# A change to a kernel

A Trainium2 kernel in raw Bass. Each change is traced through the code before it is run; then its result is given, and at the end why.

## The inputs

From the reference program:

~~~python
D_MODEL = 1024
BATCH = 1
SEQ = 512
DEPTH = 2
D_MIX = D_MODEL
HG_HEADS = 4
HG_DK = 128
HG_DV = 128
HG_W = HG_HEADS * HG_DV
HG_CHUNK = 64
NSA_HEADS = 8
NSA_KV_HEADS = 2
NSA_DH = 64
NSA_G = NSA_HEADS // NSA_KV_HEADS
NSA_W = NSA_HEADS * NSA_DH
KV_W = NSA_KV_HEADS * NSA_DH
CMP_BLOCK = 32
CMP_STRIDE = 16
CMP_HIDDEN = 128
SLC_BLOCK = 64
SLC_TOPK = 16
SLC_Q_BLOCK = 64
WINDOW = 512
Q_BLOCK = 128
FORCE_SCORE = 1e4
ROPE_THETA = 500000.0
ROPE_DIM = NSA_DH // 4
PLE_DIM = 256
RMS_EPS = 1e-6
IN_SPLITS = (HG_W,) * 5 + (NSA_W,) + (KV_W,) * 6 + (3 * NSA_HEADS, NSA_W)
IN_COLS = 5 * HG_W + NSA_W + 6 * KV_W + 3 * NSA_HEADS + NSA_W
MEM_LEN = 256
CONV_WIDTH = 256
CONV_K = 3
RET_HEADS = 4
RET_QK_DIM = 64
RET_V_DIM = 128
RET_CHUNK = 128
RET_QK = RET_HEADS * RET_QK_DIM
RET_V = RET_HEADS * RET_V_DIM
ROPE_BASE = 10000.0
SG_GROUPS = 4
SG_GROUP_DIM = 64
SG_WIDTH = SG_GROUPS * SG_GROUP_DIM
SG_CHUNK = 128
N_BRANCH = 3
XA_HEADS = 4
XA_HEAD_DIM = D_MODEL // XA_HEADS
def setup_inputs(seed=0):
    out = dict(first_inputs(seed))
    for name, value in second_inputs(seed + 1).items():
        if name != "x":
            out[name + "_2"] = value
    return out
def setup_inputs(seed=0):
    import zlib
    import numpy as np
    out = dict(_drawn_inputs(seed))
    spreads = {}
    factors = {'hgrn_onorm_g': 3.812,
     'nsa_qnorm_g': 8.0,
     'nsa_knorm_g': 8.0,
     'cmp_pe': 4.693,
     'ple_norm_g': 4.327,
     'ret_gn_2': 7.25,
     'sg_ln_2': 8.0,
     'norm_xa_2': 8.0,
     'norm_mem_2': 8.0,
     'norm_ffn_2': 2.951,
     'final_norm_2': 2.854}
    for name, (base, spread) in spreads.items():
        noise = np.random.default_rng([zlib.crc32(name.encode()), seed]).standard_normal(out[name].shape)
        drawn = base * np.exp(spread * noise) if base else spread * noise
        out[name] = __import__('jax').numpy.asarray(drawn.astype(out[name].dtype))
    for name, factor in factors.items():
        out[name] = (out[name] * factor).astype(out[name].dtype)
    return out
~~~

## The kernel

This version passes the check below. Parts that the changes do not touch are left out, as marked.

~~~python
from contextlib import ExitStack
import numpy as np
import concourse.bass as bass
from concourse import mybir
F32 = mybir.dt.float32
F32R = mybir.dt.float32r
BF16 = mybir.dt.bfloat16
U8 = mybir.dt.uint8
ALU = mybir.AluOpType
ACT = mybir.ActivationFunctionType
AX = mybir.AxisListType.X
P = 128
# ... lines 13 to 20 left out
HG = 4
# ... lines 22 to 25 left out
NCMP = (T - 32) // 16 + 1
# ... lines 27 to 74 left out
    return [(w, 0, KD, c0 + P * i, P) for i in range(tiles)]
def tm_chunks(w, c0, cols, tiles=KD, step=2, k0=0):
    return [(w, k, min(step, k0 + tiles - k), c0, cols) for k in range(k0, k0 + tiles, step)]
class Signal:
    def __init__(self, sem, before, per):
        self.sem, self.before, self.per = sem, before, per
        self.made = self.seen = 0
    def up(self):
        self.made += 1
        return self.sem, 1
    def at(self, l, n):
        return self.sem, l * self.per + (self.before + n)
    def next(self, l):
        self.seen += 1
        return self.at(l, self.seen)
    def last(self, l):
        return self.at(l, self.made)
class Groups:
    def __init__(self, steps, groups_of, banks, filled, emptied):
        self.place, used, turn = {}, [0] * 8, {}
        for step in steps:
            for name, choice in groups_of(step):
                n = turn.get(choice, 0)
                turn[choice] = n + 1
                b = choice[n % len(choice)]
                self.place[name] = (b, used[b])
                used[b] += 1
        self.banks, self.f, self.e = banks, filled, emptied
    def ps(self, name):
        return self.banks[self.place[name][0]]
    def free(self, name, l):
        b, n = self.place[name]
        return self.e[b].at(l, n)
    def full(self, name):
        return self.f[self.place[name][0]].up()
    def filled(self, name, l):
        b, n = self.place[name]
        return self.f[b].at(l, n + 1)
    def empty(self, name):
        return self.e[self.place[name][0]].up()
    def evacuated(self, name, l):
        b, n = self.place[name]
        return self.e[b].at(l, n + 1)
ALL, LOW, HIGH = tuple(range(8)), (0, 1, 2, 3), (4, 5, 6, 7)
def merged_in(main, side, first):
    out, n = list(main[:first]), len(main) - first
    done = 0
    for i, step in enumerate(main[first:]):
        out.append(step)
        upto = -(-len(side) * (i + 1) // n)
        out += side[done:upto]
        done = upto
    return out
def fm(kind, w, c0, tiles):
    return [("fm", kind, i, s) for i, s in enumerate(fm_chunks(w, c0, tiles))]
def tm(kind, *a, **k):
    specs = tm_chunks(*a, **k)
    return [("tm", kind, i, len(specs), s) for i, s in enumerate(specs)]
HEADS = [TT // (qt + 1) for qt in range(TT)]
UNITS = [(qt, g, br) for qt in range(TT) for g in range(NKV) for br in range(2)]
ROWS = [(u, i) for u, (qt, _, _) in enumerate(UNITS) for i in range(NG // HEADS[qt])]
TURNS = [(u, kt) for u, (qt, _, _) in enumerate(UNITS) for kt in range(qt + 1)]
P_ROWS, TURN_SLOTS, TURN_LEAD = 10, 3, 2
def rows_of(u):
    return [j for j, (v, _) in enumerate(ROWS) if v == u]
def attention_steps():
    out, t, j, scored, shared, compressed = [], 0, 0, [], [], []
    def product(t):
        u, kt = TURNS[t]
        qt, g, br = UNITS[u]
        after = [("c_val", qt, g), ("y_part", qt, g)] if br == 1 and kt == qt else []
# ... lines 146 to 152 stand in the diff
        slot = []
        u, kt = TURNS[t]
        qt, g, br = UNITS[u]
        turned = all(i in weighed for i in rows_of(u))
        if turned:
            slot += [("turn", t)]
            t += 1
            if qt and kt == 0 and (g, br) == (0, 0):
                compressed = compressed_steps(qt)
        slot += [("exp", i) for i in scored]
        weigh, shared, scored = shared, scored, []
        slot += [("recip", i) for i in weigh]
        for _ in range(2):
            if j < len(ROWS) and (j < P_ROWS or t > TURNS.index((ROWS[j - P_ROWS][0], UNITS[ROWS[j - P_ROWS][0]][0]))):
                v, i = ROWS[j]
                if scored and (UNITS[v][0], i) != (2, 3):
                    break
                slot += [("score", j)]
# ... lines 171 to 178 stand in the diff
            slot += product(t - 1 - TURN_LEAD)
        out += slot
    assert j == len(ROWS)
    return out, [product(t) for t in range(len(TURNS) - TURN_LEAD, len(TURNS))]
FILL = [("w_out", 0, HG, 256 * c, 256) for c in range(2)]
def place(steps, at, more, ahead=False):
    i = steps.index(at) + (not ahead)
    steps[i:i] = more
def steps_one():
    main = (tm("v", "w_in", 1024, 512) + tm("go", "w_in", 1536, 512) + tm("z", "w_in", 2048, 512)
            + tm("nq", "w_in", 2560, 512)
            + tm("ks", "w_in", 3328, 256) + tm("kw", "w_in", 3584, 280))
    side = []
    for h in range(HG):
        side += [("hg_prep", h), ("hg_same", h)]
        for lv in range(LEVELS):
            side += [("hg_level", h, lv)]
            side += [("z_gate", lv // 2)] if (h, lv) in ((2, 1), (2, 3)) else []
            side += [("z_exp", 2)] if (h, lv) == (2, 5) else []
        side += [("hg_kv", h)] + ([("z_gate", 2)] if h == HG - 1 else []) + [("hg_out", h)]
        side += {1: [("z_exp", 0), ("z_exp", 1)], 2: [("z_exp", 3)]}.get(h, [])
    hq = fm("hq", "w_in", 0, HG)
    low = [("fm_low", *x) for x in hq[:3]]
    s = low[:2] + [("turn_high", "mix")] + low[2:] + hq[:3] + [("sums", "mix")] + hq[3:] + [("rows", "mix")]
    hf = fm("hf", "w_in", 512, HG)
    early, late = ([(f"forget_{x}", hh) for hh in range(HG)] for x in ("early", "late"))
    s += hf[:2] + early[:1] + hf[2:3] + early[1:2] + late[:1] + hf[3:] + early[2:3] + late[1:2]
    s += main[:1] + early[3:] + late[2:3] + main[1:2] + late[3:]
    s += merged_in(main[2:], side, 2)
    for step, behind in ((("z_gate", 1), ("hg_kv", 2)), (("z_exp", 3), ("hg_level", 3, 1))):
        s.remove(step)
# ... lines 210 to 218 stand in the diff
    for gate, before in ((("nz_exp", 2), ("exp", 1)), (("nz_exp", 3), ("exp", 2)), (("nz_gate", 2), ("weigh", 1)), (("nz_gate", 3), ("weigh", 2))):
        main.insert(main.index(before), gate)
    out0 = tm("out0", "w_out", 0, 512, tiles=HG, k0=HG)
    out1, pg1 = tm("out1", "w_out", 512, 512), tm("pg1", "w_pg", 512, 512)
    place(main, ("score", 0), [("fill", 0, FILL[0])], ahead=True)
    place(main, ("score", 2), [("fill", 1)])
    place(main, ("turn", 2), [("fill_add", 0), ("fill_add", 1)], ahead=True)
    place(main, ("value", 33), [("fill", 2)])
    place(main, ("value", 35), [("fill_add", 2)])
    place(main, ("value", 36), [("fill", 3, FILL[1])])
    place(main, ("value", 37), [("fill_add", 3)])
    pp = [tm(f"pp{n}", "w_pp", 512 * n, 512, tiles=2) for n in range(2)]
    s += main + [("p_turn",)] + out1[:1] + last[0] + last[1] + out1[1:2] + out0
    s += out1[2:3] + [("turn_low", "ple")] + out1[3:] + pp[0] + [("turn_high", "ple"), ("sums", "ple")]
    s += tm("pg0", "w_pg", 0, 512) + pp[1] + pg1[:2] + [("turn_low", "mix")] + pg1[2:]
    return s
def followed(steps):
    out = list(steps)
    for i, (step, after) in enumerate(zip(steps, steps[1:])):
        if step[0] == "tm" and step[2] == step[3] - 1 and after[0] in ("hg_level", "hg_prep", "hg_same"):
            out[i:i + 2] = after, step
    return out
def sums_behind(steps):
    out = list(steps)
    i = next(i for i, step in enumerate(out) if step[:3] == ("tm", "nq", 3))
    j = next(j for j in range(i, len(out)) if out[j][0] == "hg_level")
    out.insert(j, out.pop(i))
    return out
HALVED_ONE = [("hq", i) for i in range(3)]
HALF = KD // 2
def turn_groups(step, rows_bank):
    if step[0] == "rows":
        return [(("rows", step[1]), rows_bank)]
    low, high = (LOW, HIGH) if step[1] == "ple" else (HIGH, LOW)
    if step[0] == "turn_low":
        return [((step[1], k), (low[k],)) for k in range(HALF)]
    return [((step[1], HALF + k), (high[k],)) for k in range(HALF)]
def groups_one(step):
    kind = step[0]
    if kind in ("turn_low", "turn_high", "rows"):
        return turn_groups(step, (0,))
    if kind == "fm_low" or kind == "fm" and step[1:3] not in HALVED_ONE:
        return [((step[-3], step[-2]), HIGH)]
    if kind == "tm":
        high = 4 * (step[1] in ("out1", "pp1"))
        return [((step[1], tt), (high + tt,)) for tt in range(TT)] if step[2] == 0 else []
    if kind == "hg_prep":
        return [(("kd", step[1]), HIGH)]
    if kind == "hg_same":
        return [(("A", step[1], LEVELS), HIGH)]
    if kind == "hg_level":
        return [(("A", step[1], step[2]), HIGH)] + ([(("kv", step[1]), HIGH)] if step[2] == KV_LEVEL else [])
    if kind == "hg_out":
        return [(("o", step[1]), HIGH)]
    if kind == "hg_turn":
        return [(("yT", step[1]), HIGH)]
    if kind == "p_turn":
        return [(("pT", k), HIGH) for k in range(PLE // P)]
    if kind == "q_norm":
        return [(("qn", n), HIGH) for n in range(NG)]
    if kind == "q_rope":
        return [(("qr", n), HIGH) for n in range(NG)]
    if kind == "k_turn":
        return [(("kT", g, br), HIGH) for g in range(NKV) for br in range(2)]
    if kind == "c_in":
        return ([(("pe",), HIGH)] if step[1] == 0 else []) + [(("ct", step[1], g), HIGH) for g in range(NKV)]
    if kind == "c_hid":
        return [(("ch", step[1]), (0,))] if step[2] == 0 else []
    if kind == "c_out":
        return [(("co",), HIGH)]
    if kind == "c_key":
# ... lines 290 to 303 left out
def pieces(spec):
    return (0, 1) if (spec[0] == "w_out" and spec[1] >= HG) or (spec[0] == "w_in" and spec[3] == 3864) else (None,)
# ... lines 306 to 373 left out
        return [(("ro", step[1]), HIGH)]
    if kind == "ret_turn":
        return [(("ybT", step[1]), HIGH)]
    if kind == "sg_w":
        return [(("ws",), HIGH)]
    if kind == "sg_mix":
        return [(("vm", tt), LOW) for tt in range(TT)]
    if kind == "sg_turn":
        return [(("ycT", k), LOW) for k in range(2)]
    if kind == "mg_turn":
        return [(("mT", tt, step[1]), ((HIGH, LOW)[step[1]][tt],)) for tt in range(TT)]
    if kind == "mem":
        return [(("mm", k), LOW) for k in range(KD)]
    if kind == "xatt":
        hh, qt = step[1:]
        return [(("xs", *divmod(u, TT)), (0, 1) if u < 12 else (2, 7, 0, 1)) for u in scored_in(hh * TT + qt)] + [(("xp", hh, qt), (4, 3))]
    if kind == "xfirst":
        return [(("xs", 0, u), (0, 1)) for u in range(2)]
    if kind == "xout":
        return [(("xo", step[1], i), (5, 6) if step[1] < XH - 1 else (0, 1)) for i in range(2)]
    return []
def build(nc, d, out, counts):
    made = []
    with ExitStack() as ctx:
        def sb(name, shape, dt=F32, where=ctx):
            return where.enter_context(nc.sbuf_tensor(name, shape, dt))
        def sem(name):
            return ctx.enter_context(nc.semaphore(name))
        raw = sb("raw", [P, SLOTS, SLOT])
        whi = sb("whi", [P, SLOTS, SLOT], F32R)
        wlo = sb("wlo", [P, SLOTS, SLOT], F32R)
        h = sb("h", [P, TT, D])
        xhi = sb("xhi", [P, KD, T], F32R)
        xlo = sb("xlo", [P, KD, T], F32R)
        ident = sb("ident", [P, P])
        eps = sb("eps", [P, 1])
        ones = sb("ones", [P, 1])
        mix_gains = sb("mix_gains", [P, 2 * DEPTH + 1, KD])
        ple_gains = sb("ple_gains", [P, DEPTH, KD])
        all_gains2 = sb("all_gains2", [P, DEPTH, 3, KD])
        gmix = sb("gmix", [P, KD])
        gple = sb("gple", [P, KD])
        zero = sb("zero", [P, 1])
        ss = sb("ss", [P, TT])
        rstd = sb("rstd", [P, TT])
        minus = sb("minus", [P, TT])
        squared = sb("squared", [P, TT])
        lnv = sb("lnv", [P, 32])
        et = sb("et", [P, 2, T])
        turned_at = nc.sbuf_base
        sq = sb("sq", [P, 2, T])
        tA, tB, tC, tD = (sb(f"t{c}", [P, T]) for c in "ABCD")
        diag = tD[:, :].rearrange("p (t q) -> p t q", t=TT)
        row = tD
        assert nc.sbuf_base == turned_at + TURN_SLOTS * 2 * T * 4
        Pt = nc.alloc_sbuf_tensor_at("Pt", [P, TURN_SLOTS, 2, T], F32R, offset=turned_at)
        banks = [ctx.enter_context(nc.psum_tensor(f"bank{b}", [P, 512], F32)) for b in range(8)]
        one = ExitStack()
        k1 = {n: sb("k1_" + n, [P, w], where=one) for n, w in d["w1"].items() if n not in ("ident", "causal")}
        identb = sb("identb", [P, P], BF16, one)
        causal = sb("causal", [P, P], BF16, one)
        masks = sb("masks", [P, LEVELS + 1, P], U8, one)
        lbraw = sb("lbraw", [P, 2, HG], where=one)
        lbt = sb("lbt", [P, DEPTH, 3, HG], where=one)
        lbs = sb("lbs", [P, 6, HG], where=one)
        lbc = sb("lbc", [P, 3, HG], where=one)
        onorm = sb("onorm", [P, P], where=one)
        qg = sb("qg", [P, DH], where=one)
        kg = sb("kg", [P, 3, DH], where=one)
        w2 = sb("w2", [P, 2, DH], where=one)
        pe_raw = sb("pe_raw", [P, P], where=one)
        qT = sb("qT", [P, HG, T], where=one)
        dE = sb("dE", [P, 2, T], where=one)
        Ql = sb("Ql", [P, 2, T], where=one)
        Kl = sb("Kl", [P, 2, T], where=one)
        At = sb("At", [P, 2, TT, P], where=one)
        decays_at = nc.sbuf_base
        decays = sb("decays", [P, 4, T], where=one)
        eB, kdx, qdec, kdec = (decays[:, i, :] for i in range(4))
        fx = (dE[:, 0, :], dE[:, 1, :], Kl[:, 0, :], Kl[:, 1, :])
        fa, fb, fc, ft = (tA[:, :], et[:, 0, :]), (tB[:, :], sq[:, 0, :]), (tC[:, :], sq[:, 1, :]), (Ql[:, 0, :], Ql[:, 1, :])
        chi1 = nc.alloc_sbuf_tensor_at("chi1", [P, 16, 2, NCMP], F32R, offset=decays_at)
        clo1 = nc.alloc_sbuf_tensor_at("clo1", [P, 16, 2, NCMP], F32R, offset=decays_at + 16 * 2 * NCMP * 4)
        kdt = tC[:, :].rearrange("p (c d) -> p c d", c=TT)
        ebl = sb("ebl", [P, 2, TT], where=one)
        S = tB[:, 0:(TT - 1) * P].rearrange("p (c d) -> p c d", c=TT - 1)
        ssh = sb("ssh", [P, TT], where=one)
        rsh = sb("rsh", [P, TT], where=one)
        kk = sb("kk", [P, TT, 2, P], where=one)
        vv = sb("vv", [P, TT, 2, P], where=one)
        nzs = sb("nzs", [P, TT, T], where=one)
        gts = sb("gts", [P, TT, 3, NH], where=one)
        ssq = sb("ssq", [P, TT, NH], where=one)
        rsq = sb("rsq", [P, TT, NH], where=one)
        ssk = sb("ssk", [P, 16], where=one)
        rsk = sb("rsk", [P, 16], where=one)
        peT = sb("peT", [P, 2, 16], where=one)
        ssc = sb("ssc", [32, 2], where=one)
        rsc = sb("rsc", [32, 2], where=one)
        mx = sb("mx", [P, NH], where=one)
        nm = sb("nm", [P, 4, HEADS[0]], where=one)
        sums = sb("sums", [P, 8, NG], where=one)
        coef = sb("coef", [P, 8, NG], where=one)
        sumc = sb("sumc", [P, NH], where=one)
        qTn = qT
        cin = dE[:, :, :].rearrange("p a t -> p (a t)")[:, 0:16 * 2 * NCMP].rearrange("p (j g c) -> p j g c", j=16, g=2)
        cs = eB[:, 0:NH * NCMP].rearrange("p (h c) -> p h c", h=NH)
        ce = kdx[:, 0:NH * NCMP].rearrange("p (h c) -> p h c", h=NH)
        pcT = et[0:32, :, :]
        hid = Ql[:, 0, 0:4 * NCMP].rearrange("p (w c) -> p w c", w=2)
        kcn = Ql[:, 1, 0:P].rearrange("p (g d) -> p g d", g=NKV)
        vc = eB[0:32, 256:256 + P].rearrange("p (g d) -> p g d", g=NKV)
        kcT = eB[:, 384:512]
        kvc = decays[:, :, :].rearrange("p i (w a d) -> p i w a d", a=2, d=DH)
        p_raw = kk[:, :, :, :].rearrange("p t b c -> p t (b c)")
        y = (qdec, kdec)
        with ExitStack() as early:
            bT = sb("bT", [P, HG, T], where=early)
            paired_at = nc.sbuf_base
            kT = sb("kT", [P, HG, T], where=early)
            ghg = sb("ghg", [P, TT, T], where=early)
            v = sb("v", [P, TT, T], where=early)
            q = sb("q", [P, TT, NG, NKV, DH], where=early)
        kk2 = nc.alloc_sbuf_tensor_at("kk2", [P, TT, 2, NKV, 2 * DH], F32, offset=paired_at)
        khh = sb("khh", [P, NKV, 2, T], F32R, one)
        qhl = sb("qhl", [P, NH, T], F32R, one)
        with ExitStack() as middle:
            chi0, clo0 = (sb(n, [P, 16, 2, NCMP], F32R, middle) for n in ("chi0", "clo0"))
        with ExitStack() as middle:
            kll = sb("kll", [P, NKV, 2, T], F32R, middle)
        pT = sb("pT", [P, 2, 2, T], F32R, one)
        vhi, vlo = (sb(n, [P, TT, 2, P], F32R, one) for n in ("vhi", "vlo"))
        def p_row(j):
            j %= P_ROWS
            if j >= 8:
                return vv[:, 2 * (j - 8):2 * (j - 8) + 2].rearrange("p t b c -> p (t b c)")
            t = (dE, Ql, Kl, At)[j // 2][:, j % 2]
            return t.rearrange("p c q -> p (c q)") if j // 2 == 3 else t
        def p_share(u, m):
            qt = UNITS[u][0]
            n = (qt + 1) * P
            i, w = divmod(m, HEADS[qt])
            return p_row(rows_of(u)[i])[:, w * n:(w + 1) * n]
        one.close()
        two = ExitStack()
        k2 = {n: sb("k2_" + n, [P, w], where=two) for n, w in d["w2"].items()}
        gains2 = sb("gains2", [P, 3, KD], where=two)
        gxa, gmem, gffn = (gains2[:, i, :] for i in range(3))
        convw = sb("convw", [P, 2, 3], where=two)
        sgb = sb("sgb", [P, SGG], where=two)
        ssm = sb("ssm", [P, 8], where=two)
        rsm = sb("rsm", [P, 8], where=two)
        mux = sb("mux", [P, TT], where=two)
        ssv = sb("ssv", [P, TT], where=two)
        rsv = sb("rsv", [P, TT], where=two)
        nmx = sb("nmx", [P, 4], where=two)
        sumx = sb("sumx", [P, 4], where=two)
        recx = sb("recx", [P, 4], where=two)
        mix = ExitStack()
        yaT = sb("yaT", [P, 2, 2, T], F32R, mix)
        ybT = sb("ybT", [P, 2, RH, T], F32R, mix)
        with ExitStack() as early:
            qp1, kp1, qx1 = (sb(n, [P, T], where=early) for n in ("qp1", "kp1", "qx1"))
        ycT = sb("ycT", [P, 2, 2, T], F32R, mix)
        mg = sb("mg", [P, TT, D], where=mix)
        qkr = mg[:, 0:2, :].rearrange("p a (b h d) -> p (a b) h d", b=2, d=RK)
        v2 = mg[:, 2:4, :].rearrange("p a (b n) -> p (a b) n", b=2)
        gg = sb("gg", [P, TT, T], where=mix)
        ga = sb("ga", [P, TT, T], where=mix)
        qp0, kp0, qx0 = (sb(n, [P, T], where=mix) for n in ("qp0", "kp0", "qx0"))
        qp, kp, qx = (qp0, qp1), (kp0, kp1), (qx0, qx1)
        ds = sb("ds", [P, T], where=mix)
        R = sb("R", [P, TT - 1, P], where=mix)
        wsT = sb("wsT", [P, SGG, P], where=mix)
        sgw = sb("sgw", [P, SGG, P], where=mix)
        cx = sb("cx", [P, 2, T], where=mix)
        zp = sb("zp", [P, 2, T + 2], where=mix)
        retgn = sb("retgn", [P, T], where=mix)
        sgln = sb("sgln", [P, 256], where=mix)
        mix.close()
        xat = ExitStack()
        mmT = sb("mmT", [P, 2, KD, MEM], F32R, xat)
        xoT = mmT[:, :, :, :].rearrange("p a (k b) m -> p a k (b m)", b=2)
        qx8 = sb("qx8", [P, 2, 4, T], F32R, xat)
        kx8 = sb("kx8", [P, 2, KD, MEM], F32R, xat)
        vx = sb("vx", [P, 2, MT, D], F32R, xat)
        Px = sb("Px", [P, 4, MEM], where=xat)
        with ExitStack() as early:
            mem = sb("mem", [P, MT, D], where=early)
        PxT = sb("PxT", [P, 2, 2, MT, T], F32R, xat)
        xat.close()
        ffn = ExitStack()
        gT = sb("gT", [P, 2, HALVES[0][1], T], F32R, ffn)
# ... lines 567 to 651 left out
        def tensor_one(pe, l):
# ... lines 653 to 740 left out
            def step_tm(step):
                kind, i = step[1], step[2]
                if kind == "nz":
# ... lines 744 to 755 left out
            def step_fill(step):
# ... lines 757 to 759 left out
                if tt == 0:
                    for c in range(2):
                        pe.wait_ge(*ring.split(l, number1[("fill", 3 * c, FILL[c])]))
                    pe.wait_ge(*G.evacuated(("yT", HG - 1), l))
                pe.wait_ge(*G.free(name, l))
                for c, s in enumerate(slots):
                    o = G.ps(name)[:, 256 * c:256 * (c + 1)]
                    for k in range(HG):
# ... lines 768 to 773 left out
                        mm = pe.matmul(o, b, wh, start=False, stop=(k == HG - 1))
# ... lines 775 to 827 left out
            def step_q_norm(step):
# ... lines 829 to 831 left out
            def step_q_rope(step):
# ... lines 833 to 835 left out
            def step_k_turn(step):
# ... lines 837 to 840 left out
            def step_c_in(step):
                w = step[1]
                if w == 0:
                    pe.wait_ge(params[0], l * PARAMS_ONE + PARAMS_ONE)
                    pe.wait_ge(*G.evacuated(("kc", TT - 1), l))
# ... lines 846 to 867 left out
            def step_c_out(step):
# ... lines 869 to 871 left out
                for w in range(2):
                    for g in range(NKV):
                        mm = pe.matmul(G.ps(("co",))[0:NCMP, (2 * w + g) * DH:(2 * w + g + 1) * DH],
                                       hid[:, w, g * NCMP:(g + 1) * NCMP], w2[:, w, :], start=True, stop=True)
# ... lines 876 to 942 left out
            table = {"fill": step_fill, "turn_low": step_turn_low, "turn_high": step_turn_high, "rows": step_rows, "fm_low": step_fm_low,
                     "fm": step_fm, "tm": step_tm, "p_turn": step_p_turn, "hg_prep": step_hg_prep,
                     "hg_level": step_hg_level, "hg_same": step_hg_same, "hg_out": step_hg_out, "hg_turn": step_hg_turn,
                     "q_norm": step_q_norm, "q_rope": step_q_rope, "k_turn": step_k_turn, "c_in": step_c_in,
# ... lines 947 to 951 left out
        def scalar_one(act, l):
# ... lines 953 to 980 left out
            def square_place():
                i = n_sq[0]
                n_sq[0] += 1
                act.wait_ge(*(sigs["ss"].at(l, i - 1) if i >= 2 else fg_t.at(l, HG)))
# ... lines 985 to 1049 left out
            def step_tm(step):
# ... lines 1051 to 1053 left out
                for tt in range(TT):
# ... lines 1055 to 1070 left out
                    elif kind == "nq":
                        act.wait_ge(*G.filled(name, l))
                        src = G.ps(name)[:, :].rearrange("p (g n d) -> p g n d", g=NKV, n=NG)
                        nc.scalar.activation(q[:, tt, :, 0, :], src[:, 0], ACT.Identity, scale=r)
                        nc.scalar.activation(q[:, tt, :, 1, :], src[:, 1], ACT.Identity, scale=r).then_inc(*G.empty(name))
                    elif kind == "kc":
                        act.wait_ge(*G.filled(name, l))
                        src = G.ps(name)[:, 0:256].rearrange("p (w d) -> p w d", d=DH)
                        nc.scalar.activation(kvc[:, tt, :, 0, :], src, ACT.Identity, scale=r)
                        nc.scalar.activation(kvc[:, tt, :, 1, :], src, ACT.Identity, scale=r).then_inc(*G.empty(name))
                    elif kind in ("ks", "kw"):
                        br = 0 if kind == "ks" else 1
                        act.wait_ge(*G.filled(name, l))
                        nc.scalar.activation(kk[:, tt, br, :], G.ps(name)[:, 0:P], ACT.Identity, scale=r)
                        ins = nc.scalar.activation(vv[:, tt, br, :], G.ps(name)[:, P:2 * P], ACT.Identity, scale=r)
                        if br:
                            ins = nc.scalar.activation(gts[:, tt].rearrange("p b h -> p (b h)"), G.ps(name)[:, 2 * P:2 * P + 24],
                                                       ACT.Exp, scale=minus_r)
                        ins.then_inc(*G.empty(name))
                if kind == "nq":
                    for tt in range(TT):
                        place = square_place()
                        act.wait_ge(*G.evacuated(("nq", tt), l))
                        nc.scalar.activation(place, q[:, tt].rearrange("p n g d -> p (n g d)"), ACT.Square).then_inc(*sigs["sq"].up())
                        sums_made[0] += 1
            def step_gate(step):
                gate((step[0].split("_")[0], step[1]), src=nzs[:, step[1], :])
            def level_decay(hh, lv):
                act.wait_ge(*d_ready.next(l))
                nc.scalar.activation(dE[:, lv % 2, :], dE[:, lv % 2, :], ACT.Exp).then_inc(*e_ready.up())
            def step_hg_prep(step):
                hh = step[1]
                if hh == 0:
                    chunk_decays(0)
                level_decay(hh, 0)
                copy_group(kdt[:, :, :].rearrange("p c d -> p (c d)"), ("kd", hh))
            def chunk_decays(hh):
                act.wait_ge(*b_ready.at(l, hh + 1))
                if hh:
                    act.wait_ge(*prep_done.at(l, hh))
                nc.scalar.activation(eB[:, :], bT[:, hh, :], ACT.Exp)
                for c in range(TT):
                    at = slice(c * P, (c + 1) * P)
                    nc.scalar.activation(kdx[:, at], bT[:, hh, at], ACT.Exp, scale=-1.0, bias=bT[:, hh, (c + 1) * P - 1:(c + 1) * P])
                nc.scalar.activation(ebl[:, hh % 2, :], bT[:, hh, P - 1::P], ACT.Exp).then_inc(*prep_exp.up())
            def step_hg_level(step):
                hh, lv = step[1:]
                if lv + 1 < LEVELS:
                    level_decay(hh, lv + 1)
                elif hh + 1 < HG:
                    chunk_decays(hh + 1)
            def step_hg_out(step):
                name = ("o", step[1])
                place = square_place()
                act.wait_ge(*G.filled(name, l))
                nc.scalar.activation(place, G.ps(name)[:, :], ACT.Square).then_inc(*sigs["sq"].up())
                sums_made[0] += 1
                root(rsh[:, :], ssh[:, :], P, TT, sums_made[0])
            def step_hg_turn(step):
                hi(xhi[:, step[1], :], ("yT", step[1]))
            def step_p_turn(step):
                for k in range(2):
                    hi(pT[:, 0, k, :], ("pT", k))
            def step_q_root(step):
                root(rsq[:, :, :].rearrange("p t h -> p (t h)"), ssq[:, :, :].rearrange("p t h -> p (t h)"), DH, 32, sums_made[0])
            def step_q_norm(step):
                for n in range(NG):
                    copy_group(qTn[:, n, :], ("qn", n))
            def step_q_rope(step):
                for n in range(NG):
# ... lines 1141 to 1147 stand in the diff
            def step_k_pair(step):
                act.wait_ge(*k_ready.next(l))
                for x in range(2):
                    ins = nc.scalar.copy(kk2[:, :, :, :, x * DH:(x + 1) * DH].rearrange("p t b g d -> p (t b g) d"),
                                         kk[:, :, :, :].rearrange("p t b (g d) -> p (t b g) d", g=NKV))
                ins.then_inc(*k_paired.up())
            def step_k_turn(step):
                for g in range(NKV):
                    for br in range(2):
                        hi(khh[:, g, br, :], ("kT", g, br))
                act.dma_start(p_raw, d["p"][bass.ds(l, 1)].rearrange("o b (t p) c -> p (o b t) c", p=P)).then_inc(p_loaded, 16)
            def step_c_in(step):
                w = step[1]
                if w == 0:
                    copy_group(peT[:, :, :].rearrange("p w j -> p (w j)"), ("pe",), G.ps(("pe",))[:, 0:32])
                act.wait_ge(*G.evacuated(("ct", w, 1), l))
                nc.scalar.copy((chi0, chi1)[w][:, :, :, :], cin).then_inc(*sigs["hi"].up())
            def step_c_hid(step):
                if step[2] == 1:
                    gate(("ch", step[1]), 2 * NCMP)
            def step_c_out(step):
                place = square_place()
                act.wait_ge(*G.filled(("co",), l))
                ps = G.ps(("co",))
                link(nc.scalar.activation(kcT, ident[:, :], ACT.Identity, scale=0.0))
                nc.scalar.copy(vc[0:NCMP].rearrange("p g d -> p (g d)"), ps[0:NCMP, P:2 * P])
                nc.scalar.activation(place[0:NCMP, 0:P], ps[0:NCMP, 0:P], ACT.Square).then_inc(*sigs["sq"].up())
                sums_made[0] += 1
                root(rsc[0:NCMP, :], ssc[0:NCMP, :], DH, 2, sums_made[0])
            def step_c_key(step):
                act.wait_ge(*G.filled(("ck",), l))
                nc.scalar.copy(kcT[0:DH, 0:NCMP], G.ps(("ck",))[0:DH, 0:NCMP])
                nc.scalar.copy(kcT[DH:P, DH:DH + NCMP], G.ps(("ck",))[DH:P, 0:NCMP]).then_inc(*G.empty(("ck",)))
            def step_c_exp(step):
                act.wait_ge(*cs_ready.next(l))
                nc.scalar.activation(ce, cs, ACT.Exp).then_inc(*ce_done.up())
            def step_c_turn(step):
                qt = step[1]
                if qt == 0:
                    act.wait_ge(*et_read[0].at(l, 2 * TT))
                for g in range(NKV):
                    copy_group(pcT[0:NCMP, g, :], ("cp", qt, g), G.ps(("cp", qt, g))[0:NCMP, :])
            def step_exp(step):
                j = step[1]
                u, i = ROWS[j]
                qt = UNITS[u][0]
                name, n, heads = ("s", j), (qt + 1) * P, HEADS[qt]
                if j == 8:
                    act.wait_ge(*vs_ready.at(l, 2))
                if j >= P_ROWS:
                    before = ROWS[j - P_ROWS][0]
                    act.wait_ge(*G.filled(("t", TURNS.index((before, UNITS[before][0]))), l))
                act.wait_ge(*nm_ready[0].next(l))
                for w in range(heads):
                    at = slice(w * n, (w + 1) * n)
                    ins = nc.scalar.activation(p_row(j)[:, at], G.ps(name)[:, at], ACT.Exp, bias=nm[:, j % 4, w:w + 1],
                                               accum_out=sums[:, u % 8, i * heads + w:i * heads + w + 1])
                ins.then_inc(*G.empty(name))
            def step_turn(step):
                t = step[1]
                if t >= TURN_SLOTS:
                    act.wait_ge(*v_done.at(l, t - TURN_SLOTS + 1))
                hi(Pt[:, t % TURN_SLOTS, 0, :], ("t", t))
            def step_y_part(step):
                qt, g = step[1:]
                if g == NKV - 1:
                    act.wait_ge(*G.evacuated(("o_a", qt, g), l))
                    nc.scalar.copy(xhi[:, HG:KD, qt * P:(qt + 1) * P], y[qt % 2].rearrange("p (n q) -> p n q", n=NG)).then_inc(*sigs["hi"].up())
            table = {"sums": step_sums, "z_exp": step_gate, "nz_exp": step_gate,
# ... lines 1217 to 1223 stand in the diff
                if step in number1:
                    high_part(act, l, chunks1, ring1, number1[step] + HIGH_LEAD)
                if step[0] in table:
                    table[step[0]](step)
        def vector_one(dve, l):
            G = G1
            tt_, ts, stt = nc.vector.tensor_tensor, nc.vector.tensor_scalar, nc.vector.scalar_tensor_tensor
            step_sig, hi_s, ex, sq_s, ss_s, rs = dve_step[0], hi_done[0], exp_done[0], sq_done[0], ss_done[0], rs_done[0]
            n_et, n_sq = [0], [0]
            def link(ins):
                ins.then_inc(*step_sig.up())
                dve.wait_ge(*step_sig.last(l))
            def et_place():
                i = n_et[0] % 2
                n_et[0] += 1
                dve.wait_ge(*ex.next(l))
                return et[:, i, :]
            def lo(dst, name, part, src=None, gain=None):
                dve.wait_ge(*hi_s.next(l))
                ps = G.ps(name)[:, :] if src is None else src
                if gain is None:
                    tt_(dst, ps, part.bitcast(F32), ALU.subtract).then_inc(*G.empty(name))
                else:
                    stt(dst, ps, gain, part.bitcast(F32), ALU.mult, ALU.subtract).then_inc(*G.empty(name))
            def turn_half(which, k0):
                gain = {"mix": gmix, "ple": gple}[which]
                for k in range(k0, k0 + HALF):
                    lo(xlo[:, k, :], (which, k), xhi[:, k, :], gain=gain[:, k:k + 1])
            def step_turn_low(step):
                if step[1] == "ple":
                    nc.vector.tensor_copy(gmix[:, :], mix_gains[:, bass.ds(l + 1, 1), :].rearrange("p a k -> p (a k)"))
                turn_half(step[1], 0)
            def step_turn_high(step):
                if step[1] == "mix":
                    nc.vector.tensor_copy(lbc[:, :, :], lbt[:, bass.ds(l, 1), :, :].rearrange("p a c h -> p (a c) h"))
                    nc.vector.tensor_copy(gple[:, :], ple_gains[:, bass.ds(l, 1), :].rearrange("p a k -> p (a k)"))
                turn_half(step[1], HALF)
            def step_sums(step):
                dve.wait_ge(*rs.next(l))
                if step[1] == "mix":
                    nc.vector.tensor_copy(diag, rstd[:, :].unsqueeze(2).to_broadcast([P, TT, P])).then_inc(*rep_ready[0].up())
                    link(tt_(squared[:, :], rstd[:, :], rstd[:, :], ALU.mult))
            def step_rows(step):
                name = ("rows", step[1])
                dve.wait_ge(*G.filled(name, l))
                nc.vector.tensor_copy(row[:, :], G.ps(name)[:, :]).then_inc(*G.empty(name))
                dve.wait_ge(*G.evacuated(name, l))
            def step_fm(step):
                if step[1] == "hq":
                    return
                name = step[1:3]
                dve.wait_ge(*G.filled(name, l))
                tt_(fx[step[2]], G.ps(name)[:, :], row[:, :], ALU.mult).then_inc(*G.empty(name))
            def step_forget_early(step):
                hh = step[1]
                x, a, b, c, t = fx[hh], fa[hh % 2], fb[hh % 2], fc[hh % 2], ft[hh % 2]
                c1, lowest, c1a = (lbc[:, i, hh:hh + 1] for i in range(3))
                dve.wait_ge(*G.evacuated(("hf", hh), l))
                dve.wait_ge(*fg_b.at(l, hh + 1))
                link(stt(a, x, 0.0, b, ALU.min, ALU.subtract))
                tt_(c, a, x, ALU.subtract).then_inc(*fg_k.up())
                ts(t, a, c1, lowest, ALU.add, ALU.max)
                link(ts(a, a, c1a, None, ALU.add))
                stt(a, a, -1.0, a, ALU.mult, ALU.min).then_inc(*fg_c.up())
            def step_forget_late(step):
                hh = step[1]
                t = ft[hh % 2]
                dve.wait_ge(*fg_d.at(l, hh + 1))
                tt_(t, t, fb[hh % 2], ALU.add).then_inc(*fg_t.up())
                dve.wait_ge(*fg_t.at(l, hh + 1))
                for c in range(TT):
# ... lines 1295 to 1297 left out
            def step_tm(step):
# ... lines 1299 to 1301 left out
                for tt in range(TT):
# ... lines 1303 to 1309 left out
                    elif kind == "nz":
# ... lines 1311 to 1325 left out
            def step_z_gate(step):
# ... lines 1327 to 1331 left out
                if tt == TT - 1:
                    dve.wait_ge(*G.evacuated(("o", HG - 1), l))
# ... lines 1334 to 1336 left out
                g3 = ghg[:, tt, :].rearrange("p (h d) -> p h d", h=HG)
                tt_(g3, g3, onorm[:, :].unsqueeze(1).to_broadcast([P, HG, P]), ALU.mult).then_inc(*z_gated.up())
# ... lines 1339 to 1396 left out
            def step_hg_out(step):
# ... lines 1398 to 1404 left out
                if hh + 1 < HG:
# ... lines 1406 to 1419 left out
            def step_q_norm(step):
# ... lines 1421 to 1438 left out
            def step_q_rope(step):
# ... lines 1440 to 1444 left out
            def step_k_turn(step):
# ... lines 1446 to 1448 left out
            def step_k_norm(step):
                g2 = gts[:, :, :, :].rearrange("p t b h -> p (t b h)")
                dve.wait_ge(*G.evacuated(("kw", TT - 1), l))
                link(ts(g2, g2, 1.0, None, ALU.add))
                link(nc.vector.reciprocal(g2, g2))
                k3 = kk[:, :, :, :].rearrange("p t b (g d) -> p (t b g) d", g=NKV)
                s3 = Kl[:, :, :].rearrange("p a (n d) -> p (a n) d", d=DH)
                link(tt_(s3, k3, k3, ALU.mult))
                nc.vector.tensor_reduce(ssk[:, :], s3, AX, ALU.add).then_inc(*ss_s.up())
                n_sq[0] += 1
                dve.wait_ge(*rs.next(l))
                link(tt_(k3, k3, rsk[:, :].unsqueeze(2).to_broadcast([P, 16, DH]), ALU.mult))
                for br in range(2):
                    kb = kk[:, :, br, :].rearrange("p t (g d) -> p t g d", g=NKV)
                    link(tt_(kb, kb, kg[:, 1 + br, :].unsqueeze(1).unsqueeze(1).to_broadcast([P, TT, NKV, DH]), ALU.mult))
                rotate(kk[:, :, :, :].rearrange("p t b (g d) -> p t (b g) d", g=NKV), 2 * NKV, k_ready)
            def step_c_in(step):
# ... lines 1466 to 1482 left out
            def step_c_hid(step):
                if step[2] == 1:
                    name = ("ch", step[1])
                    e = et_place()[:, 0:2 * NCMP]
                    tt_(hid[:, step[1], :], e, G.ps(name)[:, 0:2 * NCMP], ALU.mult).then_inc(*G.empty(name))
# ... lines 1488 to 1543 left out
            def step_y_part(step):
# ... lines 1545 to 1550 left out
                if g == NKV - 1:
                    dve.wait_ge(*hi_s.next(l))
                    tt_(xlo[:, HG:KD, at], by_head(y[qt % 2]), xhi[:, HG:KD, at].bitcast(F32), ALU.subtract).then_inc(*y_done.up())
# ... lines 1554 to 1560 left out
            table = {"fill_add": step_fill_add, "sums": step_sums, "z_gate": step_z_gate, "nz_gate": step_nz_gate,
                     "turn_low": step_turn_low, "turn_high": step_turn_high, "rows": step_rows, "fm": step_fm,
                     "forget_early": step_forget_early, "forget_late": step_forget_late, "tm": step_tm, "p_turn": step_p_turn, "hg_prep": step_hg_prep,
                     "hg_level": step_hg_level, "hg_kv": step_hg_kv, "hg_out": step_hg_out, "hg_turn": step_hg_turn,
                     "q_root": step_q_norm, "q_rot": step_q_rot, "q_rope": step_q_rope, "k_norm": step_k_norm, "k_turn": step_k_turn, "c_in": step_c_in,
                     "c_hid": step_c_hid, "c_out": step_c_out, "c_score": step_c_score, "c_weigh": step_c_weigh,
                     "score": step_score, "recip": step_recip, "weigh": step_weigh, "turn": step_turn, "y_part": step_y_part}
# ... lines 1568 to 2311 left out
        def weights(spec, l, g=None):
# ... lines 2313 to 2315 left out
            elif g is not None:
                r0 = HG * P + g * NG * DH + (k0 - HG) * DH
# ... lines 2318 to 2421 left out
        def _(dve):
# ... lines 2423 to 2437 left out
            tt_(e2, lbraw[:, :, :], big.unsqueeze(1).to_broadcast([P, 2, HG]), ALU.subtract).then_inc(made_ready, 1)
# ... lines 2439 to 2441 left out
            link(tt_(e2, e2, big.unsqueeze(1).to_broadcast([P, 2, HG]), ALU.mult))
# ... lines 2443 to 2551 left out
~~~

## The check

Each version is built for the chip and then run in the instruction-level simulator with its race detector on. The run must end, and the outputs must be finite and agree with the reference within bounds. A version can fail by a data race, a semaphore race, a deadlock, NaN or inf, wrong values, a read of memory that it has not written, or a refusal by the build. The simulator fills memory that was never written with NaN and refuses most reads of bytes that still belong to an earlier tile.

## Change 1, to the kernel above

~~~diff
--- before.py
+++ after.py
@@ -146,7 +146,7 @@
         return [("value", t)] + after
     def compressed_steps(qt):
         return [("c_score", qt), ("c_exp", qt), ("c_weigh", qt), None, ("c_turn", qt)]
-    weighed, sent = set(), set()
+    weighed, sent, late = set(), set(), set()
     while t < len(TURNS):
         if not out:
             compressed = compressed_steps(0)
@@ -171,8 +171,8 @@
                 scored += [j]
                 j += 1
         slot += [("weigh", i) for i in weigh]
-        weighed |= sent
-        sent = set(weigh)
+        weighed |= late
+        late, sent = sent, set(weigh)
         slot += compressed[:1] if compressed and compressed[0] else []
         compressed = compressed[1:]
         if turned and t > TURN_LEAD:
@@ -210,9 +210,9 @@
         place(s, behind, [step])
     kc, nz = tm("kc", "w_in", 3072, 256, step=4), tm("nz", "w_in", 3864, 512)
     hid = [[("c_hid", w, i, (f"cmp_w1_{w}", 8 * i, 8, 0, P)) for i in range(2)] for w in range(2)]
-    s += kc[:1] + [("q_root",)] + kc[1:] + nz[:1] + [("q_norm",), ("k_norm",), ("z_gate", 3)] + nz[1:2]
-    s += [("c_in", 0), ("k_pair",), ("c_in", 1)] + nz[2:] + [("hg_turn", h) for h in range(HG)] + [("nz_exp", 0)]
-    s += hid[0][:1] + [("nz_gate", 0), ("q_rot",)] + hid[0][1:] + [("k_turn",)] + hid[1][:1] + [("q_rope",)] + hid[1][1:]
+    s += kc[:1] + [("q_root",), ("k_root",)] + kc[1:] + [("q_norm",), ("k_norm",), ("z_gate", 3)] + nz[:1] + [("c_in", 0)] + nz[1:2]
+    s += [("k_pair",), ("c_in", 1)] + nz[2:3] + [("q_rot",)] + nz[3:] + [("hg_turn", h) for h in range(HG)] + [("nz_exp", 0)]
+    s += hid[0][:1] + [("nz_gate", 0), ("k_turn",)] + hid[0][1:] + [("q_rope",)] + hid[1]
     s += [("nz_exp", 1), ("c_out",), ("nz_gate", 1)]
     main, last = attention_steps()
     main.insert(1, ("c_key",))
@@ -1141,7 +1141,7 @@
                     act.wait_ge(*G.filled(("qr", n), l))
                     for g, part in enumerate(GROUP):
                         nc.scalar.copy(qhl[part, g * NG + n, :], G.ps(("qr", n))[part, :]).then_inc(*sigs["hi"].up())
-            def step_k_norm(step):
+            def step_k_root(step):
                 sums_made[0] += 1
                 n_sq[0] += 1
                 root(rsk[:, :], ssk[:, :], DH, 16, sums_made[0])
@@ -1217,7 +1217,7 @@
                      "turn_low": step_turn_low, "turn_high": step_turn_high, "fm": step_fm,
                      "forget_early": step_forget_early, "forget_late": step_forget_late, "tm": step_tm, "p_turn": step_p_turn, "hg_prep": step_hg_prep,
                      "hg_level": step_hg_level, "hg_out": step_hg_out, "hg_turn": step_hg_turn,
-                     "q_root": step_q_root, "q_norm": step_q_norm, "q_rope": step_q_rope, "k_norm": step_k_norm, "k_pair": step_k_pair, "k_turn": step_k_turn, "c_in": step_c_in,
+                     "q_root": step_q_root, "q_norm": step_q_norm, "q_rope": step_q_rope, "k_root": step_k_root, "k_pair": step_k_pair, "k_turn": step_k_turn, "c_in": step_c_in,
                      "c_hid": step_c_hid, "c_out": step_c_out, "c_key": step_c_key, "c_exp": step_c_exp, "c_turn": step_c_turn,
                      "exp": step_exp, "turn": step_turn, "y_part": step_y_part}
             for step in followed(steps1):
~~~

### Trace

**Step 1. The hunks.**
- Hunks 1 and 2: `late` is added between `sent` and `weighed`, so ("turn", t) becomes eligible one slot later. Touched: Pt slots, p_row buffers, score and turn banks, all through list order.
- Hunk 3: `k_root` goes before `kc[1:]`; `q_norm`, `k_norm` and `z_gate 3` go before `nz[0]`; `c_in 0` and `q_rot` move earlier; `k_turn` moves from after `hid[0][1:]` to before it; `q_rope` goes before `hid[1]`.
- Hunks 4 and 5: the scalar `step_k_norm` becomes `step_k_root` under the key "k_root".

**Step 2. The attention scheduler.** The units give 4·1 + 4·2 + 4·4 + 4·4 = 44 rows and 4·(1+2+3+4) = 40 turns.
- Slot 0 scores row 0. Slot 1 emits exp 0, and its swap gives shared = [0]. Slot 2 has weigh = [0].
- Before: `sent` = {0} after slot 2, `weighed` = {0} after slot 3, and turn 0 in slot 4.
- After: `late` = {0} after slot 3, `weighed` = {0} after slot 4, and turn 0 in slot 5.

Can the list stall? Row 10 needs t > 0, because row 0 belongs to unit 0 whose only turn is turn 0. At slot 5 only about five rows are out, so turn 0 has gone by then. In the middle, for qt = 2, a unit has 4 rows. All four, and the next unit's four, fit in the ten-row window, so a unit is always fully weighed before its rows are needed for reuse. At the end `late` drains through empty slots, `t` reaches 40, and `assert j == len(ROWS)` holds. The names that `place` looks up, such as ("score", 2), ("turn", 2) and ("value", 33), still exist. Row reuse in `step_exp` waits for `G.filled(("t", ...))` of the old unit's last turn. A longer delay there does not remove that wait.

**Step 3. `k_root` against `k_norm`.** Scalar order is now q_root, k_root, kc[1], q_norm. Vector order is q_root, kc[1], k_norm.
- `root(rsk[:, :], ssk[:, :], DH, 16, sums_made[0])` depends on vector's `tensor_reduce(ssk...).then_inc(*ss_s.up())`.
- Before that reduce, vector's `k_norm` waits on another engine only at `G.evacuated(("kw", TT - 1), l)`, which scalar raised earlier in kw.

So does scalar wait for a vector step that itself waits for scalar? Through `k_norm` itself it does not. Another route is kc[1]: scalar calls `high_part(... number1[step] + HIGH_LEAD)` for it only after `k_root`, and GpSimd may have a low part there. The low part's lead is left out, so no finding rests on it. The `sums_made` and `n_sq` increments stay in order, since no `square_place` call lies between the old and new positions. The remaining "k_norm" entry is not in the scalar table and is skipped.

**Step 4. `c_in 0` after `nz[0]`.** The tensor engine waits `G.evacuated(("kc", TT - 1), l)`. Scalar evacuates kc at kc[1], before it in every list. `cin` lies in dE, and `k_norm` squares into Kl, which is separate. That part closes on the printed wait.

**Step 5. Layout of the reused bytes.** HG = 4, T = 512, TT = 4, NKV = 2, NH = 8 and NCMP = 31. Offsets are counted from the start of bT.
- early: bT 0–8192, kT 8192–16384, ghg 16384–24576, v 24576–32768, q 32768–40960. Then `early` closes.
- kk2 at `paired_at`: 8192–16384.
- khh (2·2·512·4 = 8192 bytes): 0–8192.
- qhl (8·512·4): 8192–24576.
- chi0 and clo0 in the first `middle`: 16·2·31·4 = 3968 bytes each, 24576–28544 and 28544–32512.
- That `middle` closes, and kll (8192 bytes) takes 24576–32768.

kll therefore covers all of chi0 and clo0.

**Step 6. `q_rope` against `k_turn`.** qhl heads 0–3 lie over kk2. Is kk2 still being read when scalar copies into qhl? The copies wait `G.filled(("qr", n), l)`, raised by tensor-engine transposes listed after `k_turn`. The Trainium skill's TensorE page says matmuls start and complete in program order, so the kk2 reads are over. Heads 4–7 lie over ghg, and `hg_turn` still precedes. This pair is safe.

**Step 7. `k_turn` against `c_hid 0`.** chi0 is written by `nc.scalar.copy((chi0, chi1)[w][:, :, :, :], cin)` for w = 0. Its last reader is the w = 0 hidden product, whose two steps carry weight tiles `8 * i` to 8i+7 of cmp_w1_0.
- Step ("c_hid", 0, 0, …) takes j = 0–7.
- Step ("c_hid", 0, 1, …) takes j = 8–15, which is bytes 1984–3968 of chi0 and the same part of clo0.

The c_hid body is left out, but no other printed name holds this operand.

Old list: hid[0][0], nz_gate 0, q_rot, hid[0][1], k_turn. There the kT transposes completed after both halves had been read. Vector's subtraction into kll followed `hi_s`, which follows `filled(("kT", g, br))`, so the order was closed.

New list: `hid[0][:1] + [("nz_gate", 0), ("k_turn",)] + hid[0][1:]`. The tensor engine now issues the kT transposes first and reads j = 8–15 afterwards. Scalar's `hi(khh[:, g, br, :], ("kT", g, br))` needs only the filled transpose. Vector's `lo` then waits `hi_s.next(l)` and subtracts.

Does anything hold the kll write until c_hid(0, 1) has read? Vector's `step_k_turn` has three hidden lines, the length of two loops over g and br and one `lo` call. The printed `lo` waits only on `hi_s`, and the transposes behind it no longer follow the second half.

Does anything order it the other way? Pieces (g, br) = (0,0), (0,1), (1,0) and (1,1) land at 24576, 26624, 28672 and 30720. chi0's second half at 26560–28544 meets pieces 0 and 1; clo0's at 30528–32512 meets pieces 2 and 3. In either order the operand's bytes are shared with kll. If the write comes first, c_hid reads low parts of keys; if the read comes first, it is by timing alone.

The weight chunk's split wait could order the write first only if the split of that chunk came after vector's `k_turn`. Splits run ahead of use, as `number1[step] + HIGH_LEAD` shows for scalar. So the write and the read are left unordered.

**Step 8. Remaining moves.** `q_rot` now precedes nz[3]; its scratch is in left-out lines. `p_raw` overwrites kk by DMA after the scalar k_turn, and `k_pair`'s copies of kk fed `k_turn` through `k_paired`, so that read is finished.

**Step 9. Weighing.** The fault of step 7 is structural: kll reuses chi0 and clo0, and the only order between their last read and the kll write was the list order now reversed. The race detector should meet a vector write of kll and a tensor read of chi0 or clo0 with nothing between them. Wrong values would follow if some hidden wait happened to order the write first. A deadlock through the hidden leads in step 3 is possible but not shown. The forecast is a data race.

Verdict before the run: it fails with a data race (chance of passing: 6 in 100).

### Result

The version read memory that it had not written, or went out of bounds.

~~~text
RuntimeError: Attempt to read data for sbuf tensor chi0 (id: 83) accessed memory that's potentially conflicting with
  - kll (line 399, 
~~~

## Trying a fix

Step 7 of the trace found this fault. The message, cut after "line 399,", names its pair: a read of chi0 (id 83) over kll's bytes. `k_turn` must again follow `hid[0][1:]`, the last reader of chi0 and clo0; separate bytes would cost space.

~~~diff
--- before.py
+++ after.py
@@ -213,5 +213,5 @@
     s += kc[:1] + [("q_root",), ("k_root",)] + kc[1:] + [("q_norm",), ("k_norm",), ("z_gate", 3)] + nz[:1] + [("c_in", 0)] + nz[1:2]
     s += [("k_pair",), ("c_in", 1)] + nz[2:3] + [("q_rot",)] + nz[3:] + [("hg_turn", h) for h in range(HG)] + [("nz_exp", 0)]
-    s += hid[0][:1] + [("nz_gate", 0), ("k_turn",)] + hid[0][1:] + [("q_rope",)] + hid[1]
+    s += hid[0][:1] + [("nz_gate", 0)] + hid[0][1:] + [("k_turn",), ("q_rope",)] + hid[1]
     s += [("nz_exp", 1), ("c_out",), ("nz_gate", 1)]
     main, last = attention_steps()
~~~

With both w = 0 hidden steps first, the kT transposes complete after their reads, and `lo` writes kll only behind those transposes. The kk2 reads still precede the qr copies into qhl. The run reached a read of chi0, so the early `k_root` did not stop it before that point. What remains is the early `q_rot` with its hidden scratch, `k_turn` and `q_rope` back to back in the HIGH banks, and the later turns; a hidden wait there could still fail, though the order looks sound. Chance of passing: 82 in 100.

The patched version passed the check.

The patched version passed, which confirms that `k_turn` behind `hid[0][1:]` closes the fault; it was not run on a chip. The patch cures it and gives up one part of the change, the place of `k_turn` ahead of the second w = 0 hidden step. `q_rope` stays before `hid[1]`, and the later turns, `k_root` and the early `q_rot` stand. The run also met none of the forecast's worries about hidden waits.

## Why change 1 failed

The rule is that a tensor may be written over another's bytes only behind that tensor's last read. Before the change the list order supplied this: the kT transposes stood behind both w = 0 hidden steps, and the Trainium skill's TensorE page says matmuls start and complete in program order. A chip would be harmed whenever the write lands first: the bytes are the same, and key low parts would enter the product (not run). The bodies of the tensor engine's `k_turn` and `c_hid` steps and of vector's `k_turn` are left out. That the second hidden step reads chi0, and that vector writes kll through `lo`, rests on the names, the message and the run of the patch.

The trace in hindsight. Step 7 reached the pair, but step 9 went wrong: "The race detector should meet a vector write of kll and a tensor read of chi0 or clo0 with nothing between them", and for the write coming first it named only wrong values. The check as stated also refuses a read of bytes that still belong to an earlier tile, and chi0 and kll are separate tensors at the same addresses. Whether that refusal would come before a race report was never asked.

The printed order pointed to it. The kT transposes go first in the tensor queue, and their printed `hi` and `lo` need nothing from the second hidden step, whose eight weight tiles follow on the tensor engine. A kll write ahead of some chi0 read was thus a likely case.

Recounted, the layout of step 5, the overlaps of step 7 and the 44 rows and 40 turns of step 2 hold. Step 3's open deadlock suspicion is not borne out: `k_root` keeps its place in the patched version, which ran to the end.

To carry over. When a step list is reordered in a kernel whose tensors share addresses, recheck that each old tensor's last read is still ordered before the new tensor's first write, by a wait or, as here, by its place in the queue ahead of the step that leads to that write. If that write can land first, expect the stale-read refusal as well as a race.
